# A change to a kernel

A Trainium2 kernel in Tile. Each change is traced through the code before it is run; then its result is given, and at the end why.

## The inputs

From the reference program:

~~~python
D_MODEL = 2048
BATCH = 1
SEQ = 256
DEPTH = 1
MLA_HEADS = 16
Q_LORA_RANK = 512
KV_LORA_RANK = 512
QK_NOPE_DIM = 128
QK_ROPE_DIM = 64
V_HEAD_DIM = 128
ROPE_THETA = 10000.0
Q_BLOCK = 128
SSD_EXPAND = 2
SSD_D_INNER = SSD_EXPAND * D_MODEL
SSD_HEAD_DIM = 64
SSD_HEADS = SSD_D_INNER // SSD_HEAD_DIM
SSD_GROUPS = 8
SSD_STATE = 128
SSD_CONV = 5
SSD_CHUNK = 128
SSD_CONV_DIM = SSD_D_INNER + 2 * SSD_GROUPS * SSD_STATE
FFN_DIM = 5632
FFN_CONV = 3
EPS = 1e-6
IN_WIDTHS = (Q_LORA_RANK, KV_LORA_RANK, QK_ROPE_DIM,
             SSD_D_INNER, SSD_CONV_DIM, SSD_HEADS, SSD_HEADS,
             D_MODEL, D_MODEL)
IN_DIM = sum(IN_WIDTHS)
IN_SPLITS = [int(v) for v in np.cumsum(IN_WIDTHS)[:-1]]
kernel_name = "bidir_hybrid_mla_ssd_convffn"
~~~

The reference program's inputs, by name, type and shape:

~~~text
x: float32 [1, 256, 2048]
positions: int32 [1, 256]
norm_mix_w: float32 [1, 2048]
w_in: float32 [1, 2048, 15552]
q_norm_w: float32 [1, 512]
w_uq: float32 [1, 512, 3072]
kv_norm_w: float32 [1, 512]
w_ukv: float32 [1, 512, 4096]
w_o_attn: float32 [1, 2048, 2048]
ssd_conv_w: float32 [1, 5, 6144]
ssd_conv_b: float32 [1, 6144]
a_log_fwd: float32 [1, 64]
a_log_bwd: float32 [1, 64]
dt_bias_fwd: float32 [1, 64]
dt_bias_bwd: float32 [1, 64]
ssd_d: float32 [1, 64]
ssd_norm_w: float32 [1, 4096]
w_o_ssd: float32 [1, 4096, 2048]
w_out: float32 [1, 2048, 2048]
norm_ffn_w: float32 [1, 2048]
ffn_w_up: float32 [1, 2048, 11264]
ffn_conv_w: float32 [1, 3, 11264]
ffn_conv_b: float32 [1, 11264]
ffn_w_down: float32 [1, 5632, 2048]
norm_final_w: float32 [2048]
~~~

## The kernel

This version passes the check below.

~~~python
import numpy as np
from contextlib import ExitStack
import concourse.bass as bass
import concourse.tile as tile
from concourse import mybir
from concourse._compat import with_exitstack
F32 = mybir.dt.float32
F32R = mybir.dt.float32r
I32 = mybir.dt.int32
AF = mybir.ActivationFunctionType
ALU = mybir.AluOpType
AX = mybir.AxisListType
P = 128
S = 256
D = 2048
KD = D // P
H_MLA = 16
G = 8
NFF = 44
EPS = 1e-6
QSCALE = (128 + 64) ** -0.5
_VEC = [("nmix", 16), ("qn", 4), ("kvn", 4), ("cw", 240), ("cb", 48), ("dtb", 1), ("alog", 1),
        ("dsk", 32), ("ssdn", 32), ("nffn", 16), ("fcw", 264), ("fcb", 88), ("nfin", 16)]
VOFF, _o = {}, 0
for _n, _k in _VEC:
    VOFF[_n] = _o
    _o += _k
NVEC = _o
C_ID, C_U, C_L, C_PERM, C_INVF, C_SGN = 0, 128, 256, 384, 512, 513
NCONST = 514
class Job:
    def __init__(self, src, nb, mm, evac):
        self.src, self.nb, self.mm, self.evac = src, nb, mm, evac
        self.sides, self.post = [], []
@with_exitstack
def tile_bidir_hybrid_layer(ctx: ExitStack, tc, xT, pos, vec, cst, w_in, w_r, w_v, w_qk, w_oa,
                            w_os, w_out, w_up, w_dn, out, RAWB=3, HB=5, NPG=28, NP1=24):
    nc = tc.nc
    cp = ctx.enter_context(tc.tile_pool(name="cp", bufs=1))
    wp = ctx.enter_context(tc.tile_pool(name="wp", bufs=1))
    pp = ctx.enter_context(tc.tile_pool(name="pp", bufs=1))
    gps = ctx.enter_context(tc.tile_pool(name="gps", bufs=4, space=bass.MemoryType.PSUM))
    sps = ctx.enter_context(tc.tile_pool(name="sps", bufs=4, space=bass.MemoryType.PSUM))
    dr = ctx.enter_context(tc.tile_pool(name="dr", bufs=1, space=bass.MemoryType.DRAM))
    act, dve, pe = nc.scalar, nc.vector, nc.tensor
    def page(shape, dt=F32, name="pg"):
        return pp.tile(shape, dt, tag="pg", bufs=NPG, name=name)
    def p1(shape=(P, S), dt=F32, name="p1"):
        return pp.tile(list(shape), dt, tag="p1", bufs=NP1, name=name)
    def gpsum(shape):
        return gps.tile(shape, F32, tag="g", name="g")
    def spsum(shape):
        return sps.tile(shape, F32, tag="s", name="s")
    def f32(ap):
        return ap.bitcast(F32)
    V = cp.tile([P, NVEC], F32, name="V")
    CT = cp.tile([P, NCONST], F32, name="CT")
    nc.scalar.dma_start(V[:, :16], vec[:, :16])
    xpg = []
    def load_x(q):
        t = page([P, 4, S], name=f"x{q}")
        nc.sync.dma_start(t, xT[:, 4 * q:4 * q + 4, :])
        xpg.append(t)
    ones = cp.tile([P, P], F32, name="ones")
    dve.memset(ones, 1.0)
    epsc = cp.tile([P, 1], F32, name="epsc")
    dve.memset(epsc, EPS)
    def vcol(name, i=0):
        o = VOFF[name] + i
        return V[:, o:o + 1]
    ident, U, L, PERM = (CT[:, o:o + P] for o in (C_ID, C_U, C_L, C_PERM))
    jobs = []
    raws = {}
    halves = []
    def load(i):
        if i >= len(jobs) or i in raws:
            return
        j = jobs[i]
        t = wp.tile([P, 16, P], F32, tag="raw", bufs=RAWB, name="raw")
        raws[i] = t
        if i == 0:
            for h in range(2):
                load_x(2 * h)
                nc.sync.dma_start(t[:, 8 * h:8 * h + 8, :], j.src[:, 8 * h:8 * h + 8, :])
                load_x(2 * h + 1)
        else:
            nc.sync.dma_start(t[:, :j.nb, :], j.src)
    hl = {}
    hptr = [0]
    def split_to(n):
        while hptr[0] < min(n, len(halves)):
            i, h, nb = halves[hptr[0]]
            r = raws[i][:, 8 * h:8 * h + nb, :]
            wh = wp.tile([P, 8, P], F32R, tag="wh", bufs=HB, name="wh")
            wl = wp.tile([P, 8, P], F32R, tag="wl", bufs=HB, name="wl")
            act.activation(wh[:, :nb, :], r, AF.Copy)
            dve.tensor_sub(wl[:, :nb, :], r, f32(wh[:, :nb, :]))
            hl[hptr[0]] = (wh, wl)
            hptr[0] += 1
    def mm3(ps, wH, wL, xH, xL, first, last):
        pe.matmul(ps, lhsT=wH, rhs=xH, start=first, stop=False)
        pe.matmul(ps, lhsT=wH, rhs=xL, start=False, stop=False)
        pe.matmul(ps, lhsT=wL, rhs=xH, start=False, stop=last)
    def dense(src, nb, get, evac, cell=None, k0=0, ktot=None):
        cell = {} if cell is None else cell
        ktot = nb if ktot is None else ktot
        def mm(h, n, wh, wl):
            if k0 == 0 and h == 0:
                cell["ps"] = gpsum([P, S])
            for b in range(n):
                k = k0 + 8 * h + b
                xh, xl = get(k)
                mm3(cell["ps"], wh[:, b, :], wl[:, b, :], xh, xl, k == 0, k == ktot - 1)
        def ev():
            if k0 + nb == ktot:
                evac(cell["ps"])
        j = Job(src, nb, mm, ev)
        jobs.append(j)
        return j
    def token_sums(accs):
        ss = spsum([P, 2])
        for c in range(2):
            for i, a in enumerate(accs):
                pe.matmul(ss[:, c:c + 1], lhsT=a[:, c * P:(c + 1) * P], rhs=ones[:, :1], start=i == 0,
                          stop=i == len(accs) - 1)
        return ss
    def rsqrt_tok(ss, n):
        r = cp.tile([P, 2], F32, tag="rt", bufs=3, name="rtok")
        act.activation(r, ss, AF.Sqrt, scale=1.0 / n, bias=epsc)
        dve.reciprocal(r, r)
        return r
    def spread(r):
        dg = p1((P, 2, P), name="dg")
        ps = spsum([P, S])
        for c in range(2):
            dve.tensor_scalar(dg[:, c, :], ident, r[:, c:c + 1], None, ALU.mult)
            pe.matmul(ps[:, c * P:(c + 1) * P], lhsT=ones, rhs=dg[:, c, :], start=True, stop=True)
        return ps
    def rsqrt_of(accs, n, name):
        ps = spread(rsqrt_tok(token_sums(accs), n))
        r = p1(name=name)
        act.activation(r, ps, AF.Copy)
        return r
    nHL, xHL, r_x = {}, {}, {}
    def emit_xw(q):
        hi, lo = page([P, 4, S], F32R, name="xH"), page([P, 4, S], F32R, name="xL")
        for k in range(4):
            x, w = xpg[q][:, k, :], vcol("nmix", 4 * q + k)
            act.activation(hi[:, k, :], x, AF.Identity, scale=w)
            dve.scalar_tensor_tensor(lo[:, k, :], x, w, f32(hi[:, k, :]), ALU.mult, ALU.subtract)
        xHL[q] = (hi, lo)
    def emit_xsq():
        acc = page([P, 4, S], name="xacc")
        act.activation(acc, xpg[0], AF.Square)
        for q in range(1, 4):
            sq = page([P, 4, S], name="xsq")
            act.activation(sq, xpg[q], AF.Square)
            dve.tensor_add(acc, acc, sq)
        dve.tensor_add(acc[:, 0:2, :], acc[:, 0:2, :], acc[:, 2:4, :])
        r_x["acc"] = acc
    def emit_xr():
        acc = r_x.pop("acc")
        r_x["t"] = rsqrt_tok(token_sums([acc[:, 0, :], acc[:, 1, :]]), D)
        ps = spread(r_x["t"])
        r_x["r"] = p1(name="r_x")
        act.activation(r_x["r"], ps, AF.Copy)
    def emit_n(q):
        hi, lo = page([P, 4, S], F32R, name="nH"), page([P, 4, S], F32R, name="nL")
        for k in range(4):
            x = xpg[q][:, k, :]
            dve.scalar_tensor_tensor(x, x, vcol("nmix", 4 * q + k), r_x["r"], ALU.mult, ALU.mult)
        act.activation(hi, xpg[q], AF.Copy)
        dve.tensor_sub(lo, xpg[q], f32(hi))
        nHL[q] = (hi, lo)
    def getx(k):
        hi, lo = xHL[k // 4]
        return hi[:, k % 4, :], lo[:, k % 4, :]
    def getn(k):
        hi, lo = nHL[k // 4]
        return hi[:, k % 4, :], lo[:, k % 4, :]
    rot = {}
    def emit_rope_tables():
        cosT = rot["c"] = p1(name="cosT")
        sinT = rot["s"] = p1(name="sinT")
        pi_ = p1(dt=I32, name="posi")
        nc.scalar.dma_start(pi_, pos.broadcast_to([P, S]))
        a = p1(name="ang")
        k = p1(name="angk")
        kh = p1(name="angkh")
        dve.tensor_copy(a, pi_)
        dve.tensor_scalar(a, a, CT[:, C_INVF:C_INVF + 1], None, ALU.mult)
        MAGIC = 12582912.0
        dve.tensor_scalar(k, a, float(np.float32(1.0 / (2 * np.pi))), MAGIC, ALU.mult, ALU.add)
        dve.tensor_scalar(k, k, MAGIC, None, ALU.subtract)
        dve.tensor_scalar(kh, k, 1.0 / 2048.0, MAGIC, ALU.mult, ALU.add)
        dve.tensor_scalar(kh, kh, MAGIC, 2048.0, ALU.subtract, ALU.mult)
        dve.tensor_sub(k, k, kh)
        rest = 2 * np.pi
        for bits in (9, 21, 33):
            c = float(np.floor(rest * 2.0 ** bits) / 2.0 ** bits)
            rest -= c
            for t in (kh, k):
                dve.scalar_tensor_tensor(a, t, -c, a, ALU.mult, ALU.add)
        lim = float(np.nextafter(np.float32(np.pi), np.float32(0)))
        dve.tensor_scalar(a, a, lim, -lim, ALU.min, ALU.max)
        act.activation(sinT, a, AF.Sin)
        act.activation(cosT, a, AF.Sin, scale=0.5)
        dve.tensor_mul(cosT, cosT, cosT)
        dve.tensor_scalar(cosT, cosT, -2.0, 1.0, ALU.mult, ALU.add)
        dve.tensor_scalar(sinT, sinT, CT[:, C_SGN:C_SGN + 1], None, ALU.mult)
    def rope(q, oH, oL):
        sw = spsum([P, S])
        pe.matmul(sw, lhsT=PERM, rhs=q, start=True, stop=True)
        t = p1(name="rt")
        dve.tensor_mul(t, sw, rot["s"])
        dve.tensor_mul(q, q, rot["c"])
        dve.tensor_add(t, t, q)
        act.activation(oH, t, AF.Copy)
        dve.tensor_sub(oL, t, f32(oH))
    lat = {}
    def lat_evac(which, m):
        def ev(ps):
            if m == 0:
                lat[which] = page([P, 4, S], name=which)
                lat[which + "s"] = p1(name=which + "s")
            sq = lat[which + "s"] if m == 0 else p1(name="sq1")
            act.activation(lat[which][:, m, :], ps, AF.Copy)
            act.activation(sq, ps, AF.Square)
            if m:
                dve.tensor_add(lat[which + "s"], lat[which + "s"], sq)
        return ev
    def lat_norm(which, wname):
        u = cp.tile([P, 2], F32, tag="rt", bufs=3, name="u")
        dve.tensor_mul(u, token_sums([lat[which + "s"]]), r_x["t"])
        dve.tensor_mul(u, u, r_x["t"])
        v = rsqrt_tok(u, 512)
        dve.tensor_mul(v, v, r_x["t"])
        ps = spread(v)
        r = p1(name="r_" + which)
        act.activation(r, ps, AF.Copy)
        t = lat[which]
        for k in range(4):
            dve.scalar_tensor_tensor(t[:, k, :], t[:, k, :], vcol(wname, k), r, ALU.mult, ALU.mult)
        hi, lo = page([P, 4, S], F32R, name="latH"), page([P, 4, S], F32R, name="latL")
        act.activation(hi, t, AF.Copy)
        dve.tensor_sub(lo, t, f32(hi))
        lat[which + "HL"] = (hi, lo)
    dts = {}
    dtok = p1((P, 2, P), name="dtok")
    acs = p1((P, 2, P), name="acs")
    wsuf = cp.tile([P, 2, 64], F32, name="wsuf")
    nea = cp.tile([P, 1], F32, name="nea")
    acsD = dr.tile([2, P, P], F32, name="acsD")
    def dt_evac(ps):
        v = p1(name="dtv")
        dve.tensor_scalar(v, ps, vcol("dtb"), None, ALU.add)
        dts["v"] = v
    def dt_softplus():
        v = dts["v"]
        act.activation(nea, vcol("alog"), AF.Exp)
        e, t, t2, o = p1(name="e"), p1(name="t"), p1(name="t2"), p1(name="o")
        act.activation(e, v, AF.Abs)
        act.activation(e, e, AF.Exp, scale=-1.0)
        dve.tensor_scalar(t, e, 2.0, None, ALU.add)
        dve.reciprocal(t, t)
        dve.tensor_mul(t, t, e)
        dve.tensor_mul(t2, t, t)
        n = 9
        dve.tensor_scalar(o, t2, 2.0 / (2 * n + 1), 2.0 / (2 * n - 1), ALU.mult, ALU.add)
        for k in range(n - 2, -1, -1):
            dve.tensor_mul(o, o, t2)
            dve.tensor_scalar(o, o, 2.0 / (2 * k + 1), None, ALU.add)
        dve.tensor_mul(o, o, t)
        dve.scalar_tensor_tensor(o, v, 0.0, o, ALU.max, ALU.add)
        dts["dt"] = o
        a = p1(name="a")
        dve.tensor_scalar(a, o, nea, -1.0, ALU.mult, ALU.mult)
        dts["a"] = a
    def dt_tokens():
        ps = spsum([P, 2, S])
        for i, nm in enumerate(("dt", "a")):
            for c in range(2):
                pe.transpose(ps[:, i, c * P:(c + 1) * P], dts[nm][:, c * P:(c + 1) * P], ident)
        at = p1((P, 2, P), name="atok")
        act.activation(dtok, ps[:, 0, :].rearrange("p (c h) -> p c h", c=2), AF.Copy)
        act.activation(at, ps[:, 1, :].rearrange("p (c h) -> p c h", c=2), AF.Copy)
        dts["at"] = at
    def dt_cumsum():
        at = dts["at"]
        ps = spsum([P, 2, P])
        tot = spsum([P, 2, 64])
        for c in range(2):
            pe.matmul(ps[:, c, :64], lhsT=U, rhs=at[:, c, :64], start=True, stop=True)
            pe.matmul(ps[:, c, 64:], lhsT=L, rhs=at[:, c, 64:], start=True, stop=True)
            pe.matmul(tot[:, c, :], lhsT=ones, rhs=at[:, c, 64 * c:64 * c + 64], start=True, stop=True)
        act.activation(acs, ps, AF.Copy)
        w = p1((P, 2, 64), name="w")
        for c in range(2):
            h = slice(64 * c, 64 * c + 64)
            dve.tensor_sub(w[:, c, :], tot[:, c, :], acs[:, c, h])
        act.activation(w, w, AF.Exp)
        for c in range(2):
            h = slice(64 * c, 64 * c + 64)
            dve.tensor_mul(wsuf[:, c, :], w[:, c, :], dtok[:, c, h])
    def dt_rows():
        ps = spsum([P, 2, P])
        for c in range(2):
            pe.transpose(ps[:, c, :], acs[:, c, :], ident)
        row = p1((P, 2, P), name="row")
        act.activation(row, ps, AF.Copy)
        for c in range(2):
            nc.sync.dma_start(acsD[c], row[:, c, :])
    qk, vv, rp, oT = {}, {}, {}, {}
    kr = {}
    def kr_evac(ps):
        t = p1(name="krf")
        act.activation(t, ps, AF.Copy)
        dts["krf"] = t
    def kr_rope():
        kr[0], kr[1] = p1(dt=F32R, name="krH"), p1(dt=F32R, name="krL")
        rope(dts["krf"], kr[0], kr[1])
    def r_job(i):
        hi, lo = lat["qHL"]
        cell = {}
        def mm(h, n, wh, wl):
            ps = gpsum([P, 2, S])
            cell[h] = ps
            for b in range(2):
                for k in range(4):
                    mm3(ps[:, b, :], wh[:, 4 * b + k, :], wl[:, 4 * b + k, :], hi[:, k, :], lo[:, k, :],
                        k == 0, k == 3)
            t = page([P, 2, S], name="rf")
            act.activation(t, ps, AF.Copy)
            cell["f", h] = t
        def ev():
            pass
        def ro():
            for h in range(2):
                t = page([P, 2, 2, S], F32R, name="rp")
                for b in range(2):
                    rope(cell["f", h][:, b, :], t[:, 0, b, :], t[:, 1, b, :])
                rp[2 * i + h] = t
        j = Job(w_r[i], 16, mm, ev)
        jobs.append(j)
        return j, ro
    def v_job(i):
        hi, lo = lat["kvHL"]
        cell = {}
        def mm(h, n, wh, wl):
            if h == 0:
                cell["ps"] = [gpsum([P, 512]), gpsum([P, 512])]
            wH = wh.rearrange("p (k b) m -> p k (b m)", k=2)
            wL = wl.rearrange("p (k b) m -> p k (b m)", k=2)
            for t in range(2):
                ts = slice(t * P, (t + 1) * P)
                for kk in range(2):
                    k = 2 * h + kk
                    ps = cell["ps"][t]
                    pe.matmul(ps, lhsT=hi[:, k, ts], rhs=wH[:, kk, :], start=k == 0, stop=False)
                    pe.matmul(ps, lhsT=hi[:, k, ts], rhs=wL[:, kk, :], start=False, stop=False)
                    pe.matmul(ps, lhsT=lo[:, k, ts], rhs=wH[:, kk, :], start=False, stop=k == 3)
        def ev():
            vh, vl = page([P, 2, 512], F32R, name="vh"), page([P, 2, 512], F32R, name="vl")
            for t in range(2):
                act.activation(vh[:, t, :], cell["ps"][t], AF.Copy)
                dve.tensor_sub(vl[:, t, :], cell["ps"][t], f32(vh[:, t, :]))
            vv[i] = (vh, vl)
        j = Job(w_v[i], 16, mm, ev)
        jobs.append(j)
        return j
    def qk_job(i):
        def mm(h, n, wh, wl):
            hi, lo = lat["qHL" if h == 0 else "kvHL"]
            ps = gpsum([P, 2, S])
            for b in range(2):
                for k in range(4):
                    mm3(ps[:, b, :], wh[:, 4 * b + k, :], wl[:, 4 * b + k, :], hi[:, k, :], lo[:, k, :],
                        k == 0, k == 3)
            t = page([P, 2, 2, S], F32R, name="qk")
            act.activation(t[:, 0], ps, AF.Copy)
            dve.tensor_sub(t[:, 1], ps, f32(t[:, 0]))
            qk[i, h] = t
        j = Job(w_qk[i], 16, mm, lambda: None)
        jobs.append(j)
        return j
    att = {}
    def att1(h):
        q, k = qk[h // 2, 0], qk[h // 2, 1]
        b = h % 2
        r = rp[h // 4]
        rb, ro = (h // 2) % 2, 64 * (h % 2)
        ps = spsum([P, 2, S])
        for c in range(2):
            cs = slice(c * P, (c + 1) * P)
            mm3(ps[:, c, :], q[:, 0, b, cs], q[:, 1, b, cs], k[:, 0, b, :], k[:, 1, b, :], True, False)
            mm3(ps[:, c, :], r[ro:ro + 64, 0, rb, cs], r[ro:ro + 64, 1, rb, cs],
                kr[0][ro:ro + 64, :], kr[1][ro:ro + 64, :], False, True)
        m = cp.tile([P, 6], F32, tag="sm", bufs=4, name="sm")
        dve.tensor_reduce(m[:, 0:2], ps, AX.X, ALU.max)
        dve.tensor_scalar(m[:, 0:2], m[:, 0:2], -QSCALE, None, ALU.mult)
        p = page([P, 2, S], name="p")
        for c in range(2):
            act.activation(p[:, c, :], ps[:, c, :], AF.Exp, bias=m[:, c:c + 1], scale=QSCALE,
                           accum_out=m[:, 2 + c:3 + c])
        dve.reciprocal(m[:, 4:6], m[:, 2:4])
        for c in range(2):
            dve.tensor_scalar(p[:, c, :], p[:, c, :], m[:, 4 + c:5 + c], None, ALU.mult)
        att[h] = p
    def att2(h):
        p = att.pop(h)
        ps = spsum([P, 2, S])
        for kb in range(2):
            for c in range(2):
                pe.transpose(ps[:, kb, c * P:(c + 1) * P], p[:, c, kb * P:(kb + 1) * P], ident)
        t = page([P, 2, 2, S], F32R, name="pT")
        act.activation(t[:, 0], ps, AF.Copy)
        dve.tensor_sub(t[:, 1], ps, f32(t[:, 0]))
        att[h, "T"] = t
    def att3(h):
        t = att.pop((h, "T"))
        vh, vl = vv[h // 4]
        d = slice((h % 4) * P, (h % 4) * P + P)
        ps = spsum([P, S])
        for kb in range(2):
            mm3(ps, vh[:, kb, d], vl[:, kb, d], t[:, 0, kb, :], t[:, 1, kb, :], kb == 0, kb == 1)
        if h % 2 == 0:
            oT[h // 2] = page([P, 2, 2, S], F32R, name="oT")
        o = oT[h // 2]
        act.activation(o[:, 0, h % 2, :], ps, AF.Copy)
        dve.tensor_sub(o[:, 1, h % 2, :], ps, f32(o[:, 0, h % 2, :]))
    def geto(k):
        return oT[k // 2][:, 0, k % 2, :], oT[k // 2][:, 1, k % 2, :]
    ta, ts_ = {}, {}
    def gate_evac(store, m):
        def ev(ps):
            if m % 4 == 0:
                store[m // 4] = page([P, 4, S], name="gate")
            act.activation(store[m // 4][:, m % 4, :], ps, AF.Tanh, scale=0.5)
        return ev
    mixD = dr.tile([4, P, 4, S], F32, name="mixD")
    def oa_evac(m):
        def ev(ps):
            t = ta[m // 4]
            dve.scalar_tensor_tensor(t[:, m % 4, :], t[:, m % 4, :], 1.0, ps, ALU.add, ALU.mult)
            if m % 4 == 3:
                nc.sync.dma_start(mixD[m // 4], t)
        return ev
    class Grp:
        pass
    grp = [Grp() for _ in range(G)]
    ypg = {}
    ssd_ss = {}
    def conv5(ps, cb, o):
        act.activation(o, ps, AF.Identity, scale=vcol("cw", 2 * 48 + cb), bias=vcol("cb", cb))
        for k, a, b in ((0, slice(2, S), slice(0, S - 2)), (1, slice(1, S), slice(0, S - 1)),
                        (3, slice(0, S - 1), slice(1, S)), (4, slice(0, S - 2), slice(2, S))):
            dve.scalar_tensor_tensor(o[:, a], ps[:, b], vcol("cw", k * 48 + cb), o[:, a], ALU.mult, ALU.add)
        act.activation(o, o, AF.Silu)
    def bc_evac(g, which):
        def ev(ps):
            o = p1(name="bcf")
            conv5(ps, (32 if which == "B" else 40) + g, o)
            hi, lo = p1(dt=F32R, name="bcH"), p1(dt=F32R, name="bcL")
            act.activation(hi, o, AF.Copy)
            dve.tensor_sub(lo, o, f32(hi))
            setattr(grp[g], which, (hi, lo))
        return ev
    def x_evac(g, j):
        def ev(ps):
            if j == 0:
                grp[g].x = page([P, 4, S], name="xs")
            conv5(ps, 4 * g + j, grp[g].x[:, j, :])
        return ev
    def z_evac(g, j):
        def ev(ps):
            if j == 0:
                grp[g].z = page([P, 4, S], name="sz")
            act.activation(grp[g].z[:, j, :], ps, AF.Silu)
        return ev
    def ssd_load(g):
        q = grp[g]
        q.F, q.B_ = {}, {}
        for c in range(2):
            for d, st in ((0, q.F), (1, q.B_)):
                st[c] = page([P, 8, P], name="FB")
                r0 = 64 * d + 8 * g
                nc.sync.dma_start(st[c], acsD[c:c + 1, r0:r0 + 8, :].broadcast_to([P, 8, P]))
    def ssd_decay(g, c):
        q = grp[g]
        F, B = q.F[c], q.B_[c]
        if c == 0:
            q.pr = page([P, 4, S], name="pr")
        for hh in range(2):
            hs = slice(64 * hh, 64 * hh + 64)
            act.activation(q.pr[hs, :, c * P:(c + 1) * P], (B if c == 0 else F)[hs, hh::2, :], AF.Exp)
        for h in range(8):
            i = 8 * g + h
            dve.tensor_scalar(F[:, h, :], F[:, h, :], acs[:, c, i:i + 1], None, ALU.subtract)
            dve.scalar_tensor_tensor(F[:, h, :], B[:, h, :], acs[:, c, 64 + i:65 + i], F[:, h, :],
                                     ALU.subtract, ALU.min)
        act.activation(F, F, AF.Exp)
    def ssd_cb(g):
        q = grp[g]
        ps = spsum([P, 2, S])
        for c in range(2):
            cs = slice(c * P, (c + 1) * P)
            mm3(ps[:, c, :], q.B[0][:, cs], q.B[1][:, cs], q.C[0], q.C[1], True, True)
        v = ps.rearrange("p c (d l) -> p (c d) l", d=2)
        q.cU, q.cL, q.cX = p1((P, 2, P), name="cU"), p1((P, 2, P), name="cL"), p1((P, 2, P), name="cX")
        diag = v[:, 0::3, :]
        dve.tensor_tensor(q.cU, diag, U.unsqueeze(1).broadcast_to([P, 2, P]), ALU.mult)
        dve.tensor_tensor(q.cL, diag, L.unsqueeze(1).broadcast_to([P, 2, P]), ALU.mult)
        act.activation(q.cX, v[:, 1:3, :], AF.Copy)
    def ssd_p(g, c):
        q = grp[g]
        B = q.B_[c]
        for h in range(8):
            i = 8 * g + h
            dve.tensor_scalar(B[:, h, :], q.cL[:, c, :], dtok[:, c, 64 + i:65 + i], None, ALU.mult)
            dve.scalar_tensor_tensor(B[:, h, :], q.cU[:, c, :], dtok[:, c, i:i + 1], B[:, h, :],
                                     ALU.mult, ALU.add)
    def ssd_g(g, c):
        q = grp[g]
        dve.tensor_mul(q.F[c], q.F[c], q.B_[c])
    def ssd_xt(g):
        q = grp[g]
        q.xt = page([P, 2, 512], name="xt")
        q.xw = page([P, 2, 512], name="xw")
        for c in range(2):
            ps = spsum([P, 512])
            for j in range(4):
                pe.transpose(ps[:, j * P:(j + 1) * P], q.x[:, j, c * P:(c + 1) * P], ident)
            act.activation(q.xt[:, c, :], ps, AF.Copy)
            dve.tensor_tensor(q.xw[:, c, :].rearrange("p (h d) -> p h d", h=8),
                              ps.rearrange("p (h d) -> p h d", h=8),
                              wsuf[:, c, 8 * g:8 * g + 8].unsqueeze(2).broadcast_to([P, 8, 64]), ALU.mult)
    def ssd_y(g, j0):
        q = grp[g]
        if j0 == 0:
            ypg[g] = page([P, 4, S], name="y")
        px, ps = spsum([P, 2, S]), spsum([P, 2, S])
        for b in range(2):
            j = j0 + b
            js = slice(j * P, (j + 1) * P)
            for c in range(2):
                pe.matmul(px[:, b, c * P:(c + 1) * P], lhsT=q.xw[:, 1 - c, js], rhs=q.cX[:, 1 - c, :],
                          start=True, stop=True)
            for c in range(2):
                for hh in range(2):
                    h = 2 * j + hh
                    pe.matmul(ps[64 * hh:64 * hh + 64, b, c * P:(c + 1) * P],
                              lhsT=q.xt[:, c, h * 64:h * 64 + 64], rhs=q.F[c][:, h, :], start=True, stop=True)
        t = page([P, 2, S], name="yx")
        dve.tensor_mul(t, px, q.pr[:, j0:j0 + 2, :])
        y = ypg[g][:, j0:j0 + 2, :]
        for b in range(2):
            dve.scalar_tensor_tensor(y[:, b, :], q.x[:, j0 + b, :], vcol("dsk", 4 * g + j0 + b), ps[:, b, :],
                                     ALU.mult, ALU.add)
        dve.tensor_add(y, y, t)
    def ssd_fin(g, j0):
        y = ypg[g][:, j0:j0 + 2, :]
        dve.tensor_mul(y, y, grp[g].z[:, j0:j0 + 2, :])
        if g == 0 and j0 == 0:
            ssd_ss["a"] = page([P, 2, S], name="ssacc")
            act.activation(ssd_ss["a"], y, AF.Square)
        else:
            sq = page([P, 2, S], name="sq")
            act.activation(sq, y, AF.Square)
            dve.tensor_add(ssd_ss["a"], ssd_ss["a"], sq)
    yHL = {}
    r_ssd = {}
    def ssd_r():
        r_ssd["r"] = rsqrt_of([ssd_ss["a"][:, b, :] for b in range(2)], 4096, "r_ssd")
    def ssd_split(g):
        for b in range(2):
            t = page([P, 2, 2, S], F32R, name="yHL")
            for j in range(2):
                k = 2 * b + j
                w = vcol("ssdn", 4 * g + k)
                act.activation(t[:, 0, j, :], ypg[g][:, k, :], AF.Identity, scale=w)
                dve.scalar_tensor_tensor(t[:, 1, j, :], ypg[g][:, k, :], w, f32(t[:, 0, j, :]),
                                         ALU.mult, ALU.subtract)
            yHL[2 * g + b] = t
    def gety(k):
        return yHL[k // 2][:, 0, k % 2, :], yHL[k // 2][:, 1, k % 2, :]
    mixS, mHL = {}, {}
    def mix_load(q):
        mixS[q] = page([P, 4, S], name="mixS")
        nc.sync.dma_start(mixS[q], mixD[q])
    def os_evac(m):
        def ev(ps):
            t = ts_[m // 4][:, m % 4, :]
            o = p1(name="ms")
            dve.tensor_mul(o, ps, r_ssd["r"])
            dve.scalar_tensor_tensor(o, t, 1.0, o, ALU.add, ALU.mult)
            dve.tensor_add(o, o, mixS[m // 4][:, m % 4, :])
            if m % 2 == 0:
                mHL[m // 2] = page([P, 2, 2, S], F32R, name="mHL")
            hi, lo = mHL[m // 2][:, 0, m % 2, :], mHL[m // 2][:, 1, m % 2, :]
            act.activation(hi, o, AF.Copy)
            dve.tensor_sub(lo, o, f32(hi))
        return ev
    def getm(k):
        return mHL[k // 2][:, 0, k % 2, :], mHL[k // 2][:, 1, k % 2, :]
    hp, hHL = {}, {}
    ssh = p1(name="ssh")
    def x_load(q):
        hp[q] = page([P, 4, S], name="h")
        nc.sync.dma_start(hp[q], xT[:, 4 * q:4 * q + 4, :])
    def sumsq(acc, v, first):
        if first:
            act.activation(acc, v, AF.Square)
        else:
            sq = p1(name="sqh")
            act.activation(sq, v, AF.Square)
            dve.tensor_add(acc, acc, sq)
    def wo_evac(m):
        def ev(ps):
            h = hp[m // 4][:, m % 4, :]
            dve.scalar_tensor_tensor(h, ps, 0.5, h, ALU.mult, ALU.add)
            if m % 2 == 0:
                hHL[m // 2] = page([P, 2, 2, S], F32R, name="hHL")
            hi, lo = hHL[m // 2][:, 0, m % 2, :], hHL[m // 2][:, 1, m % 2, :]
            w = vcol("nffn", m)
            act.activation(hi, h, AF.Identity, scale=w)
            dve.scalar_tensor_tensor(lo, h, w, f32(hi), ALU.mult, ALU.subtract)
            sumsq(ssh, h, m == 0)
        return ev
    def geth(k):
        return hHL[k // 2][:, 0, k % 2, :], hHL[k // 2][:, 1, k % 2, :]
    r_ffn = {}
    def ffn_r():
        r_ffn["r"] = rsqrt_of([ssh], D, "r_ffn")
    gv, aHL = {}, {}
    def conv3(ps, cb):
        u, o = p1(name="u"), p1(name="uc")
        dve.tensor_mul(u, ps, r_ffn["r"])
        act.activation(o, u, AF.Identity, scale=vcol("fcw", 88 + cb), bias=vcol("fcb", cb))
        for k, a, b in ((0, slice(1, S), slice(0, S - 1)), (2, slice(0, S - 1), slice(1, S))):
            dve.scalar_tensor_tensor(o[:, a], u[:, b], vcol("fcw", k * 88 + cb), o[:, a], ALU.mult, ALU.add)
        return o
    def gate_ev(m):
        def ev(ps):
            o = conv3(ps, m)
            act.activation(o, o, AF.Silu)
            gv[m] = o
        return ev
    def val_ev(m):
        def ev(ps):
            o = conv3(ps, NFF + m)
            dve.tensor_mul(o, o, gv.pop(m))
            if m % 2 == 0:
                aHL[m // 2] = page([P, 2, 2, S], F32R, name="aHL")
            hi, lo = aHL[m // 2][:, 0, m % 2, :], aHL[m // 2][:, 1, m % 2, :]
            act.activation(hi, o, AF.Copy)
            dve.tensor_sub(lo, o, f32(hi))
        return ev
    ssf = p1(name="ssf")
    fin = {}
    def dn_evac(m, last):
        def ev(ps):
            h = hp[m // 4][:, m % 4, :]
            dve.tensor_add(h, h, ps)
            if last:
                if m < 15:
                    sumsq(ssf, h, m == 0)
                else:
                    fin["sq"] = p1(name="sqf")
                    act.activation(fin["sq"], h, AF.Square)
                act.activation(h, h, AF.Identity, scale=vcol("nfin", m))
        return ev
    def final():
        r = spread(rsqrt_tok(token_sums([ssf, fin["sq"]]), D))
        rb = r.unsqueeze(1)
        for q in range(4):
            for k in range(0, 4, 2):
                h = hp[q][:, k:k + 2, :]
                dve.tensor_tensor(h, rb.broadcast_to([P, 2, S]), h, ALU.mult)
                if q == 3 or k:
                    a = k if q == 3 else 0
                    nc.sync.dma_start(out[:, 4 * q + a:4 * q + k + 2, :], hp[q][:, a:k + 2, :])
    win_i = [0]
    def win(evac, get=getn):
        j = dense(w_in[win_i[0]], 16, get, evac)
        win_i[0] += 1
        return j
    late = []
    def at(slot, fn, *a):
        late.append((slot, lambda: fn(*a)))
    for m in range(4):
        win(lat_evac("q", m), getx)
    for m in range(4):
        win(lat_evac("kv", m), getx)
    win(kr_evac)
    win(dt_evac)
    at(1, emit_xsq)
    at(2, emit_xr)
    at(3, emit_rope_tables)
    for q in range(4):
        at(4 + q, emit_n, q)
    at(6, lat_norm, "q", "qn")
    at(10, lat_norm, "kv", "kvn")
    at(10, kr_rope)
    at(24, dt_softplus)
    at(26, dt_tokens)
    at(28, dt_cumsum)
    at(30, dt_rows)
    ga = [0]
    def ga_job():
        win(gate_evac(ta, ga[0]))
        ga[0] += 1
    def defer(maker, src, i):
        cell = {}
        def mm(*a):
            if "j" not in cell:
                n = len(jobs)
                r = maker(i)
                cell["j"] = r
                del jobs[n:]
            j = cell["j"][0] if isinstance(cell["j"], tuple) else cell["j"]
            j.mm(*a)
        def ev():
            j = cell["j"][0] if isinstance(cell["j"], tuple) else cell["j"]
            j.evac()
        jobs.append(Job(src[i], 16, mm, ev))
        return cell
    def R(i):
        s = len(jobs)
        c = defer(r_job, w_r, i)
        at(s + 2, lambda: c["j"][1]())
    def Vj(i):
        defer(v_job, w_v, i)
    def QK(i):
        s = len(jobs)
        defer(qk_job, w_qk, i)
        for b in range(2):
            at(s + 2 + b, att1, 2 * i + b)
            at(s + 3 + b, att2, 2 * i + b)
            at(s + 4 + b, att3, 2 * i + b)
    for it in "g g R0 V0 QK0 g QK1 V1 QK2 g QK3 V2 R1 g QK4 g QK5 V3 QK6 g QK7 g g g g".split():
        if it == "g":
            ga_job()
        elif it[0] == "R":
            R(int(it[1]))
        elif it[0] == "V":
            Vj(int(it[1]))
        else:
            QK(int(it[2]))
    for m in range(16):
        dense(w_oa[m], 16, geto, oa_evac(m))
        if ga[0] < 16:
            ga_job()
    for g in range(G):
        b = len(jobs)
        win(bc_evac(g, "B"))
        win(bc_evac(g, "C"))
        for j in range(4):
            win(x_evac(g, j))
        for j in range(4):
            win(z_evac(g, j))
        at(b - 3, ssd_load, g)
        at(b + 0, ssd_decay, g, 0)
        at(b + 3, ssd_decay, g, 1)
        at(b + 4, ssd_cb, g)
        at(b + 5, ssd_p, g, 0)
        at(b + 6, ssd_g, g, 0)
        at(b + 7, ssd_p, g, 1)
        at(b + 8, ssd_g, g, 1)
        at(b + 8, ssd_xt, g)
        at(b + 10, ssd_y, g, 0)
        at(b + 11, ssd_y, g, 2)
        at(b + 12, ssd_fin, g, 0)
        at(b + 13, ssd_fin, g, 2)
    b = len(jobs)
    for m in range(16):
        win(gate_evac(ts_, m))
    for g in range(G):
        at(b + 5 + g + (1 if g > 5 else 0), ssd_split, g)
    at(b + 6, ssd_r)
    b = len(jobs)
    for m in range(16):
        cell = {}
        dense(w_os[m, 0], 16, gety, os_evac(m), cell, 0, 32)
        dense(w_os[m, 1], 16, gety, os_evac(m), cell, 16, 32)
    for q in range(4):
        at(b + 8 * q - (1 if q else 0), mix_load, q)
    b = len(jobs)
    for m in range(16):
        dense(w_out[m], 16, getm, wo_evac(m))
    for q in range(4):
        at(b + max(4 * q - 2, 0), x_load, q)
    b = len(jobs)
    parts = ((0, 16), (16, 32), (32, 44))
    di = 0
    for pi, (m0, m1) in enumerate(parts):
        for m in range(m0, m1):
            dense(w_up[2 * m], 16, geth, gate_ev(m))
            dense(w_up[2 * m + 1], 16, geth, val_ev(m))
        n = m1 - m0
        for m in range(16):
            dense(w_dn[m][:, m0 * P:m1 * P].rearrange("p (k m) -> p k m", m=P), n,
                  lambda k, m0=m0: (aHL[(m0 + k) // 2][:, 0, k % 2, :], aHL[(m0 + k) // 2][:, 1, k % 2, :]),
                  dn_evac(m, pi == 2))
    jobs[b].post.append(ffn_r)
    assert win_i[0] == w_in.shape[0], (win_i[0], w_in.shape)
    for s, fn in late:
        jobs[s].sides.append(fn)
    base = []
    for i, j in enumerate(jobs):
        base.append(len(halves))
        for h in range((j.nb + 7) // 8):
            halves.append((i, h, min(8, j.nb - 8 * h)))
    load(0)
    nc.sync.dma_start(V[:, 16:], vec[:, 16:])
    nc.sync.dma_start(CT, cst)
    for i in range(1, RAWB):
        load(i)
    warm = spsum([P, P])
    for i in range(13):
        pe.matmul(warm, lhsT=ones, rhs=ones, start=True, stop=True)
    split_to(1)
    for q in range(4):
        emit_xw(q)
        if q == 1:
            split_to(2)
    for i, j in enumerate(jobs):
        load(i + RAWB - 1)
        for fn in j.sides:
            fn()
        for h in range((j.nb + 7) // 8):
            n = base[i] + h
            k = halves[min(n + HB - 1, len(halves) - 1)][0]
            for q in range(i, k + 1):
                load(q)
            split_to(n + HB)
            wh, wl = hl.pop(n)
            j.mm(h, halves[n][2], wh, wl)
        raws.pop(i, None)
        for fn in j.post:
            fn()
        j.evac()
    final()
def _blocks(w, cols):
    w = w[:, cols]
    k, n = w.shape
    return w.reshape(k // P, P, n // P, P).transpose(2, 1, 0, 3)
def _layout(inp):
    a = {}
    x = inp["x"].reshape(S, KD, P)
    a["xT"] = x.transpose(2, 1, 0)
    a["pos"] = inp["positions"].reshape(1, S)
    def cols(v, n):
        return v.reshape(n, P).transpose(1, 0)
    rep = np.repeat(inp["ssd_d"][0], 64)
    a["vec"] = np.concatenate([
        cols(inp["norm_mix_w"][0], 16), cols(inp["q_norm_w"][0], 4), cols(inp["kv_norm_w"][0], 4),
        cols(inp["ssd_conv_w"][0].reshape(-1), 240), cols(inp["ssd_conv_b"][0], 48),
        np.concatenate([inp["dt_bias_fwd"][0], inp["dt_bias_bwd"][0]])[:, None],
        np.concatenate([inp["a_log_fwd"][0], inp["a_log_bwd"][0]])[:, None],
        cols(rep, 32), cols(inp["ssd_norm_w"][0], 32), cols(inp["norm_ffn_w"][0], 16),
        cols(inp["ffn_conv_w"][0].reshape(-1), 264), cols(inp["ffn_conv_b"][0], 88),
        cols(inp["norm_final_w"], 16)], axis=1)
    i = np.arange(P)
    invf = (10000.0 ** (-(i % 32) / 32.0)).astype(np.float32)
    sgn = np.where((i % 64) < 32, -1.0, 1.0).astype(np.float32)
    eye = np.eye(P, dtype=np.float32)
    up = np.triu(np.ones((P, P), np.float32))
    a["cst"] = np.concatenate([eye, up, up.transpose(1, 0), eye[i ^ 32], invf[:, None], sgn[:, None]], axis=1)
    o = np.cumsum([0, 512, 512, 64, 4096, 6144, 64, 64, 2048, 2048])
    r = np.arange
    seq = [r(0, 1024), r(o[2], o[3]), r(o[2], o[3]), r(o[5], o[7])]
    seq.append(r(o[7], o[8]))
    xb = o[4]
    for g in range(G):
        seq += [xb + 4096 + g * P + r(P), xb + 5120 + g * P + r(P), xb + 512 * g + r(512),
                o[3] + 512 * g + r(512)]
    seq.append(r(o[8], o[9]))
    a["w_in"] = _blocks(inp["w_in"][0], np.concatenate(seq))
    uq = inp["w_uq"][0].reshape(4, P, 16, 192)
    ukv = inp["w_ukv"][0].reshape(4, P, 16, 256)
    a["w_r"] = uq[:, :, :, 128:].reshape(4, P, 2, 4, 128).transpose(2, 1, 3, 0, 4).reshape(2, P, 16, P)
    a["w_v"] = ukv[:, :, :, 128:].reshape(4, P, 4, 512).transpose(2, 1, 0, 3).reshape(4, P, 16, P)
    qn = uq[:, :, :, :128].reshape(4, P, 8, 2, 128)
    kn = ukv[:, :, :, :128].reshape(4, P, 8, 2, 128)
    a["w_qk"] = np.concatenate([qn, kn], axis=3).transpose(2, 1, 3, 0, 4).reshape(8, P, 16, P)
    every = r(D)
    a["w_oa"] = _blocks(inp["w_o_attn"][0], every)
    a["w_os"] = _blocks(inp["w_o_ssd"][0], every).reshape(16, P, 2, 16, P).transpose(0, 2, 1, 3, 4)
    a["w_out"] = _blocks(inp["w_out"][0], every)
    up_ = np.stack([r(5632).reshape(NFF, P), 5632 + r(5632).reshape(NFF, P)], axis=1).reshape(-1)
    a["w_up"] = _blocks(inp["ffn_w_up"][0], up_)
    a["w_dn"] = _blocks(inp["ffn_w_down"][0], every).reshape(16, P, NFF * P)
    return a
_NAMES = ["xT", "pos", "vec", "cst", "w_in", "w_r", "w_v", "w_qk", "w_oa", "w_os", "w_out", "w_up", "w_dn"]
def kernel(**inputs):
    import concourse.bacc as _bacc
    from concourse.bass_utils import run_bass_kernel_spmd as _run
    lay = _layout({k: np.asarray(v) for k, v in inputs.items()})
    nc = _bacc.Bacc("TRN2", target_bir_lowering=False, num_devices=1)
    arrays, args = {}, []
    for name in _NAMES:
        a = np.ascontiguousarray(lay[name])
        arrays[f"in_{name}"] = a
        args.append(nc.dram_tensor(f"in_{name}", a.shape, mybir.dt.from_np(a.dtype), kind="ExternalInput").ap())
    args.append(nc.dram_tensor("out_0", (P, KD, S), F32, kind="ExternalOutput").ap())
    with tile.TileContext(nc) as tc:
        tile_bidir_hybrid_layer(tc, *args)
    r = _run(nc, [arrays], core_ids=[0])
    return np.ascontiguousarray(r.results[0]["out_0"].transpose(2, 1, 0)).reshape(1, S, D)
~~~

## The check

Each version is built for the chip and then run in the instruction-level simulator with its race detector on. The run must end, and the outputs must be finite and agree with the reference within bounds. A version can fail by a data race, a semaphore race, a deadlock, NaN or inf, wrong values, a read of memory that it has not written, or a refusal by the build. The simulator fills memory that was never written with NaN and refuses most reads of bytes that still belong to an earlier tile. Tile gives a tile its slot at its first write; tiles of one tag take their slots in the order in which the code first writes them, while other ready work may be reordered; a deadlock over slots is found when the kernel is built.

## Change 1, to the kernel above

~~~diff
--- before.py
+++ after.py
@@ -118,15 +118,16 @@
         jobs.append(j)
         return j
     def token_sums(accs):
-        ss = spsum([P, 2])
-        for c in range(2):
-            for i, a in enumerate(accs):
-                pe.matmul(ss[:, c:c + 1], lhsT=a[:, c * P:(c + 1) * P], rhs=ones[:, :1], start=i == 0,
+        ss = [spsum([P, 1]), spsum([P, 1])]
+        for i, a in enumerate(accs):
+            for c in range(2):
+                pe.matmul(ss[c], lhsT=a[:, c * P:(c + 1) * P], rhs=ones[:, :1], start=i == 0,
                           stop=i == len(accs) - 1)
         return ss
     def rsqrt_tok(ss, n):
         r = cp.tile([P, 2], F32, tag="rt", bufs=3, name="rtok")
-        act.activation(r, ss, AF.Sqrt, scale=1.0 / n, bias=epsc)
+        for c in range(2):
+            act.activation(r[:, c:c + 1], ss[c], AF.Sqrt, scale=1.0 / n, bias=epsc)
         dve.reciprocal(r, r)
         return r
     def spread(r):
@@ -231,9 +232,11 @@
         return ev
     def lat_norm(which, wname):
         u = cp.tile([P, 2], F32, tag="rt", bufs=3, name="u")
-        dve.tensor_mul(u, token_sums([lat[which + "s"]]), r_x["t"])
+        ss = token_sums([lat[which + "s"]])
+        for c in range(2):
+            dve.tensor_mul(u[:, c:c + 1], ss[c], r_x["t"][:, c:c + 1])
         dve.tensor_mul(u, u, r_x["t"])
-        v = rsqrt_tok(u, 512)
+        v = rsqrt_tok([u[:, c:c + 1] for c in range(2)], 512)
         dve.tensor_mul(v, v, r_x["t"])
         ps = spread(v)
         r = p1(name="r_" + which)
@@ -493,9 +496,9 @@
         for hh in range(2):
             hs = slice(64 * hh, 64 * hh + 64)
             act.activation(q.pr[hs, :, c * P:(c + 1) * P], (B if c == 0 else F)[hs, hh::2, :], AF.Exp)
+        dve.tensor_tensor(F, F, acs[:, c, 8 * g:8 * g + 8].unsqueeze(2).broadcast_to([P, 8, P]), ALU.subtract)
         for h in range(8):
             i = 8 * g + h
-            dve.tensor_scalar(F[:, h, :], F[:, h, :], acs[:, c, i:i + 1], None, ALU.subtract)
             dve.scalar_tensor_tensor(F[:, h, :], B[:, h, :], acs[:, c, 64 + i:65 + i], F[:, h, :],
                                      ALU.subtract, ALU.min)
         act.activation(F, F, AF.Exp)
@@ -516,7 +519,7 @@
         B = q.B_[c]
         for h in range(8):
             i = 8 * g + h
-            dve.tensor_scalar(B[:, h, :], q.cL[:, c, :], dtok[:, c, 64 + i:65 + i], None, ALU.mult)
+            act.activation(B[:, h, :], q.cL[:, c, :], AF.Copy, scale=dtok[:, c, 64 + i:65 + i])
             dve.scalar_tensor_tensor(B[:, h, :], q.cU[:, c, :], dtok[:, c, i:i + 1], B[:, h, :],
                                      ALU.mult, ALU.add)
     def ssd_g(g, c):
@@ -657,6 +660,7 @@
         return ev
     ssf = p1(name="ssf")
     fin = {}
+    fin_t = cp.tile([P, 1], F32, name="fin_t")
     def dn_evac(m, last):
         def ev(ps):
             h = hp[m // 4][:, m % 4, :]
@@ -667,6 +671,8 @@
                 else:
                     fin["sq"] = p1(name="sqf")
                     act.activation(fin["sq"], h, AF.Square)
+                if m == 2:
+                    act.activation(fin_t, epsc, AF.Sqrt)
                 act.activation(h, h, AF.Identity, scale=vcol("nfin", m))
         return ev
     def final():
@@ -694,13 +700,13 @@
     win(kr_evac)
     win(dt_evac)
     at(1, emit_xsq)
-    at(2, emit_xr)
-    at(3, emit_rope_tables)
+    at(3, emit_xr)
     for q in range(4):
         at(4 + q, emit_n, q)
-    at(6, lat_norm, "q", "qn")
+    at(8, lat_norm, "q", "qn")
     at(10, lat_norm, "kv", "kvn")
-    at(10, kr_rope)
+    at(9, emit_rope_tables)
+    at(12, kr_rope)
     at(24, dt_softplus)
     at(26, dt_tokens)
     at(28, dt_cumsum)
@@ -737,7 +743,7 @@
             at(s + 2 + b, att1, 2 * i + b)
             at(s + 3 + b, att2, 2 * i + b)
             at(s + 4 + b, att3, 2 * i + b)
-    for it in "g g R0 V0 QK0 g QK1 V1 QK2 g QK3 V2 R1 g QK4 g QK5 V3 QK6 g QK7 g g g g".split():
+    for it in "g g g R0 V0 QK0 g QK1 V1 QK2 g QK3 V2 R1 g QK4 g QK5 V3 QK6 g QK7 g g g".split():
         if it == "g":
             ga_job()
         elif it[0] == "R":
~~~

### Trace

1. The hunks in order.
 - `token_sums`: one [P,2] tile becomes a list of two [P,1] PSUM tiles, tag "s", 4 bufs. The loop nest is swapped.
 - `rsqrt_tok`: one Sqrt per column of `r`.
 - `lat_norm`: per-column multiply into `u`, and a list of `u` slices goes to `rsqrt_tok`.
 - `ssd_decay`: eight `tensor_scalar` subtracts become one broadcast `tensor_tensor` on F.
 - `ssd_p`: the `cL` product moves to ScalarE with a [P,1] scale.
 - `fin_t`: a new [P,1] tile in `cp`, with one Sqrt into it at m == 2 of the last down pass.
 - Slots: `emit_xr` 2→3, `emit_rope_tables` 3→9, `lat_norm` q 6→8, `kr_rope` 10→12.
 - Item string: three leading `g` instead of two, and three trailing instead of four.

2. `token_sums`. With two accs the PE order is c0 start, c1 start, c0 stop, c1 stop. Does the second start flag clear the first group's bits? The Trainium skill's PSUM page says a start clears the has_written bits of the whole 2 KiB bank in the written quadrants, so inside one tile this interleaving would lose the first sum. Here `ss = [spsum([P, 1]), spsum([P, 1])]` gives two live tiles, each padded to its own bank. It closes. Both are read by the Sqrt or the multiply before `spread` asks for its tile, so at most three of the four "s" slots are held by this chain.

3. `rsqrt_tok` callers. `emit_xr`, `rsqrt_of` and `final` pass the result of `token_sums`, which is a list. `lat_norm` passes `[u[:, c:c + 1] for c in range(2)]`. Both columns of `r` are written before `dve.reciprocal(r, r)`. Tag "rt" has 3 slots: `r_x["t"]`, `u` and `v` in the q call. The kv call reuses the released `u` and `v`. It closes.

4. `ssd_decay`. The in1 operand `acs[:, c, 8g:8g+8]` is [P,8], broadcast to [P,8,P], and F is [P,8,P]. Element h takes acs column 8g+h, the old index `i`. Both inputs start at partition 0, and output and in0 are the same elements. The exponentials into `q.pr` read F before this line and keep that order through the WAR dependency. It closes.

5. `ssd_p`. ScalarE computes func(scale·in), with scale as a [P,1] pointer in SBUF. `dtok` is fp32 in SBUF, written in slot 26. For g = 0 the SSD jobs begin long after that. The values equal the old product, and the later VectorE op reads B[:, h, :] after it. It closes.

6. `fin_t`. Input `epsc` is 1e-6 and written at the start, so the square root is finite, and nobody reads the result. Space in bytes per partition: pg 28·4096 = 114688; p1 24·1024 = 24576; raw 3·8192 = 24576; wh and wl 10·4096 = 40960; together 204800. The `cp` pool: V 762·4 = 3048, CT 2056, ones 512, wsuf 512, epsc 4, nea 4, rt 24, sm 96, fin_t 4, sum 6260. The total is 211060 against about 208 KiB (about 212,800). Rounding the small tiles to 32 bytes adds under 300. It fits.

7. Early slots. Jobs 0–3 are the q latents, 4–7 kv, 8 kr, 9 dt. `emit_xsq` at 1 stores `acc`, and `emit_xr` at 3 pops it and writes `r_x["r"]` before `emit_n` at 4. `lat_norm("q")` at 8 comes after the job 3 evacuation; kv at 10 comes after job 7. The rope tables at 9 precede `kr_rope` at 12, and `krf` comes from job 8. Pages after slot 7: 8 for xH/xL, 8 for nH/nL and 2 latents, well below 28. It closes.

8. Item string, with indices starting at 10. New: g 10, g 11, g 12, R0 13, V0 14, QK0 15, g 16, QK1 17, V1 18, QK2 19, g 20, QK3 21, V2 22, R1 23, g 24, QK4 25, g 26, QK5 27, V3 28, QK6 29, g 30, QK7 31, g 32, g 33, g 34. That is 25 items as before, with 11 gates as before. The first `w_oa` job therefore stays at index 35.

9. First and middle consumers. R0 reads `lat["qHL"]` at 13, written at 8. Its `ro` runs at 15, after the tables. QK0 has att1(0) at 17, where `kr` (12) and `rp[0]` (15) exist. att3(0) at 19 has `vv[0]` from 14. R1 at 23 has `ro` at 25, and att1(8) runs at 27. V3 at 28 serves att3(12) at 33. These close.

10. Last consumers. For QK7, s = 31. The lines are `at(s + 4 + b, att3, 2 * i + b)`: att3(14) is at 35 and att3(15) is at 36. Is head 15 done before job 35 reads it? `dense(w_oa[m], 16, geto, oa_evac(m))` with m = 0 is job 35, and its second half takes k = 8..15. `geto(15)` returns `oT[7][:, 0, 1, :]` and `oT[7][:, 1, 1, :]`. Only att3(15) writes those, through `act.activation(o[:, 0, h % 2, :], ps, AF.Copy)` and the following `tensor_sub`. The main loop runs `for fn in j.sides: fn()` before the job's own `mm`, so slot 36 is issued after the whole of job 35.

11. Cross-check with the earlier string: QK7 stood at 30, att3(15) fell in slot 35, and the sides ran just before job 35's matmuls. The margin was exactly zero slots, and the added leading `g` removes it.

12. Could the failure be a Python error instead? `oT[7]` is created by att3(14) in slot 35 sides, so the name exists and `geto` returns a view. Could the scheduler lift the write above the read? Dependencies follow traced order, so the later write is a WAR successor of the job 35 matmuls. The PE therefore reads the odd half of a page whose only writes so far are `[:, 0, 0, :]` and `[:, 1, 0, :]`. The slot is a reused one of the 28 "pg" slots, so those bytes belong to an earlier tile, or are NaN fill if never used.

13. Slot deadlock in the shifted stretch. The second gate page is now taken at job 20 instead of 23, when few `oT` pages exist. The third is taken at 32, after the latents' last reader, job 31. Roughly 8 nH/nL + 3 gates + 6 oT + 2 v + 2 qk + 1 rp + 2 p/pT = 24 pages are then held. Job 31 itself is tighter, but its relation to the attention sides is unchanged and still two gate pages are held. No cycle is shown.

14. Weighing. The PSUM split, the broadcast subtract, the ScalarE scale and `fin_t` hold up. The one fault is certain on every schedule: job 35 reads head 15's output one slot before `att3(15)` writes it. The forecast is a refused read of unwritten or stale tile bytes; NaN on the way is the lesser alternative if the slot was never filled.

Verdict before the run: it reads memory that it has not written, or goes out of bounds (chance of passing: 3 in 100).

### Result

The version read memory that it had not written, or went out of bounds.

~~~text
RuntimeError: Attempt to read data for sbuf tensor oT_3186 (id: 368) accessed memory that's potentially conflicting with
  - p_2913 (line 47, id: 344)
~~~

## Trying a fix

Steps 8 and 10 found this fault: QK7 at job 31 puts att3(15) at slot 36, behind job 35. The conflict between oT_3186 and p_2913 fits the unwritten odd half of `oT[7]`. The repair must return QK7 to job 30; dropping the `g` between QK0 and QK1 does so and keeps three leading gates.

~~~diff
--- before.py
+++ after.py
@@ -744,5 +744,5 @@
             at(s + 3 + b, att2, 2 * i + b)
             at(s + 4 + b, att3, 2 * i + b)
-    for it in "g g g R0 V0 QK0 g QK1 V1 QK2 g QK3 V2 R1 g QK4 g QK5 V3 QK6 g QK7 g g g".split():
+    for it in "g g g R0 V0 QK0 QK1 V1 QK2 g QK3 V2 R1 g QK4 g QK5 V3 QK6 g QK7 g g g g".split():
         if it == "g":
             ga_job()
~~~

There are still 25 items and 11 gates. QK7 is job 30, so att3(15) is in the sides of job 35, before its matmuls. From QK1 at 16 on, the indices are those of the passing kernel. The new risk is QK0 next to QK1: a count of live pages comes near 27 of 28 at slot 19, with 12 for nH/nL and the latents. That fits, narrowly; a slot deadlock or a hidden second fault remains possible. Chance of passing: 88 in 100.

The patched version passed the check.

The pass bears out the order that the code gives: QK7 is job 30 again, and `att3(15)` runs in slot 35 before the matmuls of job 35. The try's "must" is too strong: QK7 could stay at job 31 if one more gate job stood before the first `w_oa` job, which would then be job 36 (not run). The patch cures the fault and keeps the third leading `g`; the gate job between QK0 and QK1 moves to the end of the string. Restoring the old string would also mend it, at the cost of that leading `g`. The page count was not measured by the run, and the patched version was not run on a chip.

## Why change 1 failed

The rule that decides the case is the simulator's, stated under The check: most reads of bytes that still belong to an earlier tile are refused, as this one was. Tile's dependencies follow traced order, so a write traced after a read is held behind it. Before the change, the fixed offsets of `QK(i)`, the place of QK7 in the item string and the string's length protected the lines, with no slot to spare. The length did not change; the place of QK7 did.

By the code a chip would multiply head 15's rows of `w_oa[0]` by leftover bytes of earlier tiles (the high part lies in the bytes of a `p` page, the low part beyond its 2048 bytes), giving wrong values for every token in block m = 0 of the attention output projection, which `w_out` then carries into the rest of the layer (not run).

The trace in hindsight. Steps 10 and 11 decided it, and both hold, as does the count in step 8.

Step 4 is false in one clause: "The exponentials into `q.pr` read F before this line". The code reads `(B if c == 0 else F)`, so they read F only for c = 1; the pass of that line is unaffected.

Step 12 left stale bytes or NaN fill open; the message settles on bytes of an earlier tile. Step 13's page total was a rough estimate; since the failing version reached the simulator, the build found no slot deadlock. The PSUM split, broadcast subtract, ScalarE scale, `fin_t` and the moved slots also stand in the patched version, so its pass covers them together in the simulator, none of them alone.

To carry over. When a job list is reordered and side work is attached at fixed offsets from each job, recompute the slot of the last side work and compare it with the index of the first job that reads its result, remembering that sides run before their own job's matmuls and after all earlier jobs.
